# A change to a kernel

A Trainium2 kernel in raw Bass. Each change is traced through the code before it is run; then its result is given, and at the end why.

## The inputs

From the reference program:

~~~python
D_MODEL = 1024
BATCH = 1
SEQ = 1024
DEPTH = 1
PLE_DIM = 256
EPS = 1e-6
GLA_HEADS = 4
GLA_DK = 64
GLA_DV = 128
GLA_RANK = 16
GLA_TAU = 16.0
GLA_CHUNK = 64
GLA_WIDTH = GLA_HEADS * GLA_DV
NSA_HEADS = 8
NSA_KV_HEADS = 2
NSA_GROUP = NSA_HEADS // NSA_KV_HEADS
NSA_DH = 64
NSA_WIDTH = NSA_HEADS * NSA_DH
NSA_KVW = NSA_KV_HEADS * NSA_DH
CMP_LEN = 32
CMP_STRIDE = 16
CMP_HIDDEN = 2 * NSA_DH
SLC_BLOCK = 64
SLC_TOPN = 16
WINDOW = 512
Q_BLOCK = 128
N_BRANCH = 3
ROPE_THETA = 500000.0
ROPE_DIM = NSA_DH // 4
MIX_WIDTH = GLA_WIDTH + NSA_WIDTH
SPLIT_SIZES = [
    GLA_HEADS * GLA_DK,
    GLA_HEADS * GLA_DK,
    GLA_WIDTH,
    GLA_RANK,
    GLA_WIDTH,
    NSA_WIDTH,
    NSA_KVW, NSA_KVW,
    NSA_KVW, NSA_KVW,
    NSA_KVW, NSA_KVW,
    NSA_HEADS * N_BRANCH,
    NSA_WIDTH,
]
IN_WIDTH = int(sum(SPLIT_SIZES))
SPLIT_POINTS = [int(v) for v in np.cumsum(SPLIT_SIZES)[:-1]]
kernel_name = "hymba_gla_nsa_sandwich_ple"
_drawn_inputs = setup_inputs
def setup_inputs(seed: int = 0) -> dict:
    key = jax.random.key(seed)
    ks = jax.random.split(key, 24)
    f32 = jnp.float32
    def nrm(k, shape, scale):
        return jax.random.normal(k, shape, f32) * scale
    def gain(k, shape):
        return 1.0 + 0.01 * jax.random.normal(k, shape, f32)
    L = DEPTH
    return {
        "x": nrm(ks[0], (BATCH, SEQ, D_MODEL), 1.0),
        "p": nrm(ks[1], (DEPTH, BATCH, SEQ, PLE_DIM), 1.0),
        "pre_norm": gain(ks[2], (L, D_MODEL)),
        "w_in": nrm(ks[3], (L, D_MODEL, IN_WIDTH), D_MODEL ** -0.5),
        "gla_a_up": nrm(ks[4], (L, GLA_RANK, GLA_HEADS * GLA_DK), GLA_RANK ** -0.5),
        "gla_a_bias": nrm(ks[5], (L, GLA_HEADS * GLA_DK), 0.1),
        "gla_out_norm": gain(ks[6], (L, GLA_DV)),
        "cmp_pos_k": nrm(ks[7], (L, CMP_LEN, NSA_DH), 0.02),
        "cmp_w1_k": nrm(ks[8], (L, CMP_LEN * NSA_DH, CMP_HIDDEN), (CMP_LEN * NSA_DH) ** -0.5),
        "cmp_w2_k": nrm(ks[9], (L, CMP_HIDDEN, NSA_DH), CMP_HIDDEN ** -0.5),
        "cmp_pos_v": nrm(ks[10], (L, CMP_LEN, NSA_DH), 0.02),
        "cmp_w1_v": nrm(ks[11], (L, CMP_LEN * NSA_DH, CMP_HIDDEN), (CMP_LEN * NSA_DH) ** -0.5),
        "cmp_w2_v": nrm(ks[12], (L, CMP_HIDDEN, NSA_DH), CMP_HIDDEN ** -0.5),
        "w_out": nrm(ks[13], (L, MIX_WIDTH, D_MODEL), MIX_WIDTH ** -0.5),
        "post_norm": gain(ks[14], (L, D_MODEL)),
        "ple_proj": nrm(ks[15], (L, PLE_DIM, D_MODEL), PLE_DIM ** -0.5),
        "ple_gate": nrm(ks[16], (L, D_MODEL, D_MODEL), D_MODEL ** -0.5),
        "ple_norm": gain(ks[17], (L, D_MODEL)),
    }
def setup_inputs(seed=0):
    import zlib
    import numpy as np
    out = dict(_drawn_inputs(seed))
    spreads = {}
    factors = {'pre_norm': 4.432,
     'gla_out_norm': 46.924,
     'cmp_pos_k': 90.107,
     'cmp_pos_v': 157.159,
     'post_norm': 124.55,
     'ple_norm': 200.0,
     'gla_a_bias': 2.776}
    for name, (base, spread) in spreads.items():
        noise = np.random.default_rng([zlib.crc32(name.encode()), seed]).standard_normal(out[name].shape)
        drawn = base * np.exp(spread * noise) if base else spread * noise
        out[name] = __import__('jax').numpy.asarray(drawn.astype(out[name].dtype))
    for name, factor in factors.items():
        out[name] = (out[name] * factor).astype(out[name].dtype)
    return out
~~~

## The kernel

This version passes the check below. Parts that the changes do not touch are left out, as marked.

~~~python
from contextlib import ExitStack
import numpy as np
import concourse.bass as bass
from concourse import mybir
F32 = mybir.dt.float32
F32R = mybir.dt.float32r
BF16 = mybir.dt.bfloat16
U16 = mybir.dt.uint16
U32 = mybir.dt.uint32
ALU = mybir.AluOpType
ACT = mybir.ActivationFunctionType
P = 128
SEQ, DM = 1024, 1024
NT = SEQ // P
KD = DM // P
EPS = 1e-6
GH, GDK, GDV, RANK = 4, 64, 128, 16
NH, NKV, DH = 8, 2, 64
GRP = NH // NKV
CLEN, CSTR = 32, 16
NCMP = (SEQ - CLEN) // CSTR + 1
CROWS = SEQ // CSTR + NCMP
WINDOW = 512
WT = WINDOW // P + 1
ROT = DH // 4 // 2
THETA = 500000.0
PLE = 256
GQ, GK, GV_, GA, GZ_ = 0, 256, 512, 1024, 1040
NQ_, NKC, NKS, NG_, NZ_ = 1552, 2064, 2320, 2832, 2856
LEVELS = (2, 4, 8, 16, 32, 64, 128)
C_ID, C_COS, C_SIN, C_CCOS, C_CSIN, C_V31, C_HALF, C_ONE, C_HEAD = 0, 128, 192, 256, 264, 272, 273, 274, 275
C_END = 277
M_SLC, M_WIN, M_CMP = 0, SEQ, SEQ + WT * P
M_END = M_CMP + NCMP + 7 * 8 + 1
# ... lines 35 to 42 left out
    end = np.arange(P, dtype=np.float32) * CSTR + CLEN - 1
# ... lines 44 to 64 left out
def chunk_plan():
    return [("gqk", True, KD, 8, 512), ("gv", False, KD, 8, 512), ("kv3", False, KD, 8, 512),
            ("nq", False, KD, 8, 512), ("ag", True, KD, 6, 304), ("gz", False, KD, 8, 512),
            ("nz", True, KD, 8, 512),
            ("wo0", False, KD, 8, 512), ("wo1", False, KD, 8, 512),
            ("pg0", False, KD, 8, 512), ("pg1", False, KD, 8, 512),
            ("pp0", False, PLE // P, 8, 512), ("pp1", False, PLE // P, 8, 512)]
def build_program(nc, a):
# ... lines 73 to 76 left out
    RAW, SPLIT = 3, 3
# ... lines 78 to 80 left out
    def region(kb):
        at = used[0]
        used[0] += int(kb * 1024)
        return at
    def sb(name, shape, dt, at):
        return nc.alloc_sbuf_tensor_at(name, shape, dt, offset=at)
# ... lines 87 to 99 left out
    GQK = sb("gla_qkT", [P, 4, SEQ], F32, R3)
    GV = sb("gla_v", [P, NT, 512], F32, R3 + 16384)
    KSW = sb("rot_keys", [P, NT, 4, DH], F32, R4)
    AG = sb("gate_rank_T", [P, SEQ], F32, R4 + 8192)
    SG = sb("sigmoid_tmp", [P, 2, 512], F32, R4 + 8192)
    RT = sb("rot_tmp", [P, 3, 512], F32, R4 + 16384)
    VS = sb("v_hi_lo", [P, NT, 2, NKV, P], F32R, R5)
    XN = sb("x_tok", [P, NT, DM], F32, R6)
    NQ = sb("nsa_q", [P, NT, NH, DH], F32, R6)
    DC = sb("cmp_in", [P, 2, NKV, SEQ], F32, R6 + 16384)
    NZ = sb("nsa_zT", [P, 4, SEQ], F32, R6 + 16384)
    W1 = sb("cmp_w1", [P, 2, 16, P], F32, R7)
    GZ = sb("gla_z", [P, NT, 512], F32, R7)
    small = [R8]
    def sm(name, shape, dt=F32, size=4):
        n = size
        for s in shape[1:]:
            n *= s
        at = small[0]
        small[0] += (n + 31) // 32 * 32
        assert small[0] <= R8 + int(7.8 * 1024)
        return sb(name, shape, dt, at)
    CT = sm("consts", [P, C_END])
    gpre = sm("pre_gain", [P, KD])
    st = sm("stats", [P, 3, 8])
    GT = sm("gates", [P, NT, NH, 3])
    VC = sm("vc_hi_lo", [P, NKV, P], F32R)
    KCN = sm("kc_tok", [P, NKV, DH])
    NM = sm("neg_max", [P, 4 * 48])
    SU = sm("exp_sum", [P, 4 * 48])
    RG = sm("gate_over_sum", [P, 4 * 48])
    ident = CT[:, C_ID:C_ID + P]
    W2 = sm("cmp_w2", [P, 2, DH])
    PB = sm("cmp_pos", [P, 2, 16])
    HC = sb("cmp_h", [P, 2, P], F32, R6 + 16384)
    HCT = sb("cmp_hT", [P, 2, 128], F32, R6 + 17408)
    SC = sb("cmp_sig", [P, 2, P], F32, R6 + 18432 + 0)
    GAU = sb("gla_a_up", [P, 256], F32, R4 + 20480)
    GGN = sb("gla_gain", [P, GDV], F32, R4 + 21504)
    GBI = sb("gla_bias", [P, 2], F32, R4 + 22016)
    XB = sb("gla_x", [P, 2, 2, SEQ], F32, R1)
    GB = sb("gla_b", [P, 2, SEQ], F32, R4 + 12288)
    GLS = sb("gla_softplus", [P, 2, SEQ], F32, R6 + 16384)
    GLZ = sb("gla_log_decay", [P, 2, SEQ], F32, R6 + 24576)
    QTI = sb("gla_q_dec", [P, 2, SEQ], F32, R1 + 24576)
    KTI = sb("gla_k_dec", [P, 2, SEQ], F32, R1 + 32768)
    KTN = sb("gla_k_dec_tok", [P, NT, 256], F32, R1 + 40960)
    ATT = sb("gla_att", [P, NT, GH, P], F32, R1 + 49152)
    OG = sb("gla_o", [P, NT, 512], F32, R1)
    QP = [sb(f"gla_q_pairs{i}", [P, 2, NT, 2, P // 2], F32, at) for i, at in enumerate((R2 + 10240, R1 + 16384))]
    GM = sb("gla_masks", [P, len(LEVELS), P], F32, R2)
    DG = sb("gla_diag", [P, NT, GH], F32, R2 + 9728)
    GS = sb("gla_state", [P, 2, 2, P], F32, R2 + 4608)
    GBL = sb("gla_decay_last", [P, 2, NT], F32, R2 + 6656)
    GSS = sb("gla_ss", [P, 3, NT * GH], F32, R2 + 6784)
    GSQ = sb("gla_sq", [P, GH, P], F32, R2 + 10240)
    QS = sb("qT_hi_lo", [P, NH, SEQ], F32R, R1)
    K1 = sb("kT_hi_hi", [P, 4, SEQ], F32R, R1 + 32768)
    K2 = sb("kT_lo_lo", [P, 4, SEQ], F32R, R1 + 49152)
    PSL = sb("p_slc", [P, 2, GRP, SEQ], F32, R3)
    PWN = sb("p_win", [P, 2, GRP, WT * P], F32, R4)
    PCM = sb("p_cmp", [P, 2, GRP, 64], F32, R4 + 20480)
    PTh = sb("pT_hi", [P, 4, 512], F32R, R2)
    PTl = sb("pT_lo", [P, 4, 512], F32R, R2 + 8192)
    KC1 = sb("kcT_hi_hi", [P, NKV, 64], F32R, R2 + 16384)
    KC2 = sb("kcT_lo_lo", [P, NKV, 64], F32R, R2 + 16896)
    MK = sb("masks", [P, M_END], U16, R6)
    OB = sb("o_low_half", [64, 512], F32, R6 + 4096)
    OT = sb("o_sum", [P, 2, P], F32, R6 + 6144)
# ... lines 169 to 172 left out
    H = sb("h_tok", [P, NT, DM], F32, R1 + 32768)
    MIX = sb("mixed", [P, NT, DM], F32, R3)
    GPO = sb("post_gain", [P, DM], F32, R4)
    GPL = sb("ple_gain", [P, DM], F32, R4 + 4096)
    TMP = sb("out_tmp", [P, 2, DM], F32, R4 + 8192)
    HTh = sb("hT_hi", [P, KD, SEQ], F32R, R1)
    HTl = sb("hT_lo", [P, KD, SEQ], F32R, R6)
    GATE = sb("ple_gate_e", [P, NT, DM], F32, R3)
    PR = sb("p_tok", [P, NT, PLE], F32, R5)
    pTh = sb("pT_ple_hi", [P, 2, SEQ], F32R, R7)
    pTl = sb("pT_ple_lo", [P, 2, SEQ], F32R, R7 + 8192)
    PSUM = ctx.enter_context(nc.psum_tensor("psum", [P, 8, 512], F32))
    def bank(i):
        return PSUM[:, i, :]
    def sem(name):
        return ctx.enter_context(nc.semaphore(name))
# ... lines 189 to 197 left out
    s_sig, s_vhi, s_gain = sem("sigmoid_made"), sem("v_hi_made"), sem("gla_z_gained")
# ... lines 199 to 209 left out
    s_kdec, s_qdec, s_kt, s_ktn, s_ds, s_st, s_o, s_og = (
        sem("k_dec_made"), sem("q_dec_made"), sem("k_turned"), sem("k_tok"), sem("state_add"), sem("state_new"), sem("gla_out"), sem("gla_out_read"))
    s_oss, s_orms, s_gend = sem("gla_sumsq"), sem("gla_rms"), sem("gla_end")
    s_qtr, s_qhi, s_qlo = sem("qk_turned"), sem("qk_hi"), sem("qk_lo")
# ... lines 214 to 225 left out
    def reader(c, b):
        name = chunks[c][0]
        if name in plain:
            return "A" if b % 2 == 0 else "D"
        if name == "ag":
            return "A" if b in (0, 1, 2, 4) else "D"
        return "A" if name in ("pg0", "pg1") else "D"
# ... lines 233 to 239 left out
    def wait_read(eng, c, b):
        eng.wait_ge(s_eva if reader(c, b) == "A" else s_evd, read_count[c, b])
    def wait_chunk_read(eng, c, upto=None):
        last = {reader(c, b): b for b in range(chunks[c][3])}
        for b in last.values():
            wait_read(eng, c, b)
# ... lines 246 to 249 left out
    def wait_used(eng, i):
        c, k = piece[i]
        if k < chunks[c][2] - 1:
            eng.wait_ge(s_wused, used_count[i])
        else:
            eng.wait_ge(s_bank, bank0[c + 1])
    def raw_count(i):
        return sum(16 * (3 if chunks[piece[j][0]][0] == "ag" else 1) for j in range(i % RAW, i + 1, RAW))
    def halves(ap, z, first):
        v = ap.rearrange("p c (n z) -> p (c n) z", z=z)
        return v[:, :, 0:z // 2] if first else v[:, :, z // 2:z]
    def decay_queries(eng, lev, par):
        z, r = LEVELS[lev], slice(64 * par, 64 * par + 64)
        def second(ap):
            return ap.rearrange("p c (t n z) -> p (c t) n z", z=z, t=NT)[:, :, :, z // 2:z]
        out = QP[lev % 2][r].rearrange("p c t r (n z) -> p (c t) r n z", z=z // 2)[:, :, par]
        return eng.tensor_tensor(out, second(XB[r, lev % 2]), second(GQK[r, 0:2]), ALU.mult)
    qorder = [t for i in range(NT // 2) for t in (i, NT - 1 - i)]
    FP = 1000
    TRING, ORING = 2, 2
    steps = [(kv, qt, br) for kv in range(NKV) for qt in qorder for br in range(3)]
    def span(qt, br):
        if br == 0:
            return 0, NCMP
        n = qt + 1 if br == 1 else min(qt + 1, WT)
        return (qt + 1 - n) * P, n * P
    units = []
    first_unit = []
    for s, (kv, qt, br) in enumerate(steps):
# ... lines 279 to 282 left out
    def whole(u):
        return u % FP == FP - 1
    def lows(u):
        return sum(not whole(v) for v in range(u + 1))
    def attention_timeline():
        ops, after = {}, {}
        for s, step in enumerate(steps):
            nk = span(*step[1:])[1]
            for g in range(GRP):
                n = GRP * s + g
                ops["score", n] = "P", 0.83 * nk + 60, s
                after["score", n] = [("mask_max", n - 2)]
                ops["mask_max", n] = "V", 1.04 * nk + 120, s
                after["mask_max", n] = [("score", n), ("turn", first_unit[s - 5] - 1 if s >= 6 else -1)]
                ops["exponent", n] = "A", 0.83 * nk + 250, s
                after["exponent", n] = [("mask_max", n)]
                e = scaler[g]
                ops["scale" + e, n] = e if e != "P" else "G", {"V": 0.6, "A": 0.83, "P": 3.6}[e] * nk + 150, s
                after["scale" + e, n] = [("gate", s)]
            ops["gate", s] = "V", 250, s
            after["gate", s] = [("exponent", GRP * s + GRP - 1)]
        for u, (s, i) in enumerate(units):
            j = s // 3
            ops["turn", u] = "P", 430, s
            after["turn", u] = [("scale" + scaler[g], GRP * s + g) for g in range(GRP)] \
                + [("high", u - TRING), ("low", u - TRING)]
            ops["high", u] = "A", 600, s
            after["high", u] = [("turn", u), ("values", u - 4)]
            if not whole(u):
                ops["low", u] = "V", 600, s
                after["low", u] = [("high", u)]
            ops["values", u] = "P", 860 if whole(u) else 430, s
            after["values", u] = [("high", u), ("low", u), ("output", j - ORING)]
        for j in range(2 * NT):
            ops["half", j] = "A", 600, 3 * j + 2
            after["half", j] = [("values", first_unit[3 * j + 3] - 1), ("output", j - 1)]
            ops["output", j] = "V", 900, 3 * j + 2
            after["output", j] = [("half", j)]
        kinds = ["values", "half", "output", "low", "high", "turn", "gate", "scaleV", "scaleA", "scaleP",
                 "exponent", "mask_max", "score"]
        queue = {k: sorted(n for kind, n in ops if kind == k) for k in kinds}
        free, end, line = {"P": 0, "V": 0, "A": 0, "G": 0}, {}, []
        while len(line) < len(ops):
            best = None
            for rank, kind in enumerate(kinds):
                if not queue[kind]:
                    continue
                op = kind, queue[kind][0]
                deps = [d for d in after[op] if d in ops]
                if any(d not in end for d in deps):
                    continue
                eng, dur, s = ops[op]
                start = max([free[eng]] + [end[d] + 100 for d in deps])
                key = (start, s, rank)
                if best is None or key < best[0]:
                    best = key, op
            (start, _, _), op = best
            eng, dur, _ = ops[op]
            free[eng] = end[op] = start + dur
            queue[op[0]].pop(0)
            line.append(op)
        return line
    timeline = attention_timeline()
    scaled = {"V": s_normd, "A": s_norma, "P": s_norm}
    def probs(s):
        kv, qt, br = steps[s]
        return (PCM, PSL, PWN)[br][:, (s // 3) % 2]
    def spread(copy, b):
        n, half = divmod(b - 2, 2)
        ps, t0 = bank(b), half * 512
        for kv in range(NKV):
            src = ps[64 * kv:64 * kv + 64]
            copy(DC[0:64, n, kv, t0:t0 + 512], src)
            ins = copy(DC[64:128, n, kv, t0:t0 + 511], src[:, 1:512]) if t0 == 0 else \
                copy(DC[64:128, n, kv, t0 - 1:t0 + 511], src)
        return ins
    block = ctx.enter_context(nc.Block())
    @block.sync
    def _(sp):
        sp.dma_start(CT[:], a["consts"]).then_inc(s_const, 16)
        sp.dma_start(gpre[:], a["pre_norm"][0].rearrange("(k p) -> p k", p=P),
                     allow_slow_non_contiguous=True).then_inc(s_const, 16)
        for t in range(NT):
            sp.dma_start(XN[:, t], a["x"][0, t * P:(t + 1) * P, :]).then_inc(s_x[t], 16)
        def load_piece(i):
            c, k = piece[i]
            name = chunks[c][0]
            if i >= RAW:
                sp.wait_ge(s_wlo, i - RAW + 1)
            dst, s_in = raw[:, i % RAW], s_raw[i % RAW]
            rows = slice(k * P, (k + 1) * P)
            w = a["w_in"][0]
            if name == "ag":
                sp.dma_start(dst[:, 0:24], w[rows, NG_:NG_ + 24]).then_inc(s_in, 16)
                sp.dma_start(dst[:, 32:48], w[rows, GA:GA + RANK]).then_inc(s_in, 16)
                sp.dma_start(dst[:, 48:304], w[rows, NKC:NKC + 256]).then_inc(s_in, 16)
                return
            if name[:2] in ("wo", "pg", "pp"):
                w = {"wo": a["w_out"], "pg": a["ple_gate"], "pp": a["ple_proj"]}[name[:2]][0]
                col = 512 * int(name[2])
            else:
                col = {"gqk": GQ, "gv": GV_, "kv3": NKS, "nq": NQ_, "gz": GZ_, "nz": NZ_}[name]
            sp.dma_start(dst, w[rows, col:col + 512]).then_inc(s_in, 16)
        for i in range(piece0[1]):
            load_piece(i)
        for n, (w1, w2, pe) in enumerate((("cmp_w1_k", "cmp_w2_k", "cmp_pos_k"),
                                          ("cmp_w1_v", "cmp_w2_v", "cmp_pos_v"))):
            for l in range(16):
                sp.dma_start(W1[:, n, l], a[w1][0, l * P:(l + 1) * P, :]).then_inc(s_small, 16)
            sp.dma_start(W2[:, n], a[w2][0]).then_inc(s_small, 16)
            sp.dma_start(PB[:, n], a[pe][0].rearrange("(l a) d -> (a d) l", a=2),
                         allow_slow_non_contiguous=True).then_inc(s_small, 16)
        sp.dma_start(GAU[32:32 + RANK, :], a["gla_a_up"][0]).then_inc(s_small, 16)
        sp.dma_start(GBI[:], a["gla_a_bias"][0].rearrange("(c p) -> p c", p=P),
                     allow_slow_non_contiguous=True).then_inc(s_small, 16)
        sp.dma_start(GGN[:], a["gla_out_norm"][0].partition_broadcast(P)).then_inc(s_small, 16)
        for i in range(piece0[1], piece0[cidx["wo0"]]):
            load_piece(i)
        wait_used(sp, piece0[cidx["wo0"]] - 1)
        sp.dma_start(GM[:], a["gla_masks"].rearrange("p (l j) -> p l j", j=P)).then_inc(s_gm, 16)
        sp.wait_ge(s_qtr, 8)
        sp.dma_start(MK[:], a["masks"]).then_inc(s_mk, 16)
        sp.wait_ge(s_pv, len(units))
        for i in range(piece0[cidx["wo0"]], piece0[cidx["wo0"]] + RAW):
            load_piece(i)
        for t in range(NT):
            sp.dma_start(H[:, t], a["x"][0, t * P:(t + 1) * P, :]).then_inc(s_h, 16)
        sp.dma_start(GPO[:], a["post_norm"][0].partition_broadcast(P)).then_inc(s_gn, 16)
        sp.dma_start(GPL[:], a["ple_norm"][0].partition_broadcast(P)).then_inc(s_gn, 16)
        sp.dma_start(PR[:], a["p"][0, 0].rearrange("(t p) d -> p t d", p=P)).then_inc(s_pin, 16)
        for i in range(piece0[cidx["wo0"]] + RAW, len(piece)):
            load_piece(i)
        for t in range(NT):
            sp.wait_ge(s_eo, t + 1)
            sp.dma_start(a["out"][0, t * P:(t + 1) * P, :], H[:, t]).then_inc(s_out, 16)
        sp.wait_ge(s_out, 16 * NT)
    @block.tensor
    def _(pe):
        pe.wait_ge(s_const, 32)
        for half in range(2):
            pe.wait_ge(s_xn, 4 * half + 4)
            for k in range(KD):
                u = half * KD + k
# ... lines 426 to 463 left out
        def xt(k):
            return XTh[:, k], XTl[:, k]
# ... lines 466 to 510 left out
        for lev in range(len(LEVELS)):
            pe.wait_ge(s_dec_x, 2 * lev + 2)
            pe.wait_ge(s_dec_q, lev + 1)
            for t in range(NT):
# ... lines 515 to 520 left out
                mm.then_inc(s_lv, 1)
        pe.wait_ge(s_cp, NT * len(LEVELS))
        pe.wait_ge(s_kdec, 1)
        for w in range(4):
# ... lines 525 to 529 left out
        for t in range(NT):
# ... lines 531 to 537 left out
            if t >= 2:
                pe.wait_ge(s_og, t - 1)
            if t >= 1:
                pe.wait_ge(s_qdec, 1)
# ... lines 542 to 544 left out
                r = slice(64 * par, 64 * par + 64)
                out = bank(4 + 2 * (t % 2) + par)[:, ct * P:(ct + 1) * P]
                mm = pe.matmul(out, ATT[:, t, h], GV[:, t, h * P:(h + 1) * P],
                               start=True, stop=(t == 0))
                if t:
                    mm = pe.matmul(out, QTI[r, ct, t * P:(t + 1) * P], GS[r, t % 2, ct],
                                   start=False, stop=True)
            mm.then_inc(s_o, 1)
        pe.wait_ge(s_og, NT)
        pe.wait_ge(s_gend, NT)
        for u in range(13):
            if u >= 8:
                pe.wait_ge(s_qlo, u - 7)
            for i in range(4):
                t = 4 * (u % 2) + i
                if u < 8:
                    src = NQ[:, t, u // 2 * 2:u // 2 * 2 + 2].rearrange("p h d -> p (h d)")
                elif u < 12:
                    k = (u - 8) // 2 * 2
                    src = KSW[:, t, k:k + 2].rearrange("p h d -> p (h d)")
                if u < 12:
                    mm = pe.transpose(bank(u % 8)[:, i * P:(i + 1) * P], src, ident)
            if u == 12:
                mm = pe.transpose(bank(u % 8)[:, 0:NCMP], KCN[0:NCMP].rearrange("p h d -> p (h d)"),
                                  ident[0:NCMP, 0:NCMP])
            mm.then_inc(s_qtr, 1)
        pe.wait_ge(s_qlo, 13)
        def scores(n):
            s, g = divmod(n, GRP)
            kv, qt, br = steps[s]
            k0, nk = span(qt, br)
            if n >= 2:
                pe.wait_ge(s_ttr, n - 1)
            lhs = QS[:, kv * GRP + g, qt * P:(qt + 1) * P]
            for c0 in range(0, nk, 512):
                w = min(512, nk - c0) if br else NCMP + 1
                out = bank(n % 2 * 2 + c0 // 512)[:, 0:w]
                if br == 0:
                    kk = [KC1[:, kv], KC2[:, kv]]
                else:
                    ks = slice(k0 + c0, k0 + c0 + w)
                    kk = [K1[:, (br - 1) * NKV + kv, ks], K2[:, (br - 1) * NKV + kv, ks]]
                pe.matmul(out, lhs, kk[0], start=True, stop=False)
                mm = pe.matmul(out, lhs, kk[1], start=False, stop=True)
            mm.then_inc(s_qk, 1)
        def tile_made(u):
            if whole(u):
                pe.wait_ge(s_phi, u + 1)
            else:
                pe.wait_ge(s_plo, lows(u))
# ... lines 595 to 624 left out
        for kind, n in timeline:
# ... lines 626 to 639 left out
        def mixed(k):
            return (MGh[:, k], MGl[:, k]) if k < 4 else (MNh[:, k - 4], MNl[:, k - 4])
# ... lines 642 to 666 left out
    def _(act):
        chain = [0]
        def link(ins):
            chain[0] += 1
            ins.then_inc(s_a, 1)
            act.wait_ge(s_a, chain[0])
# ... lines 673 to 676 left out
        def split_hi(i):
            c, k = piece[i]
            w = chunks[c][4]
            act.wait_ge(s_raw[i % RAW], raw_count(i))
            if i >= SPLIT:
                wait_used(act, i - SPLIT)
            act.activation(Wh[:, i % SPLIT, 0:w], raw[:, i % RAW, 0:w], ACT.Copy).then_inc(s_whi, 1)
# ... lines 684 to 735 left out
        def softplus(n):
            if n == 0:
                act.wait_ge(s_z, 4)
                act.activation(GLS[:], GLZ[:], ACT.Abs).then_inc(s_soft, 1)
                return
            act.wait_ge(s_soft, n)
            if n == 1:
                act.activation(GLS[:], GLS[:], ACT.Exp, scale=-1.0).then_inc(s_soft, 1)
            else:
                act.activation(GLS[:], GLS[:], ACT.Ln, bias=1.0).then_inc(s_sp, 1)
        def chunk_work(c, start):
            for k in range(start, chunks[c][2]):
                split_hi(piece0[c] + k)
                if k == 1 and c > 0 and chunks[c - 1][0] not in ("ag", "nz"):
                    read_out(c - 1)
                if chunks[c][0] == "gz" and k in (2, 3, 4):
                    softplus(k - 2)
        for c in range(cidx["wo0"]):
            chunk_work(c, 2 if c == 0 else 0)
            if chunks[c][0] == "ag":
# ... lines 756 to 761 left out
                act.activation(VC[0:NCMP, :, 0:DH], bank(7)[0:NCMP, 0:P].rearrange("p (c d) -> p c d", c=2),
                               ACT.Copy).then_inc(s_cvh, 1)
        read_out(cidx["nz"])
        def decays_to_ends():
            act.activation(QTI[:], GB[:], ACT.Exp, scale=1.0 / 16).then_inc(s_dec_t, 1)
            act.activation(GBL[:], GB[:].rearrange("p c (t j) -> p c t j", j=P)[:, :, :, P - 1], ACT.Exp,
                           scale=1.0 / 16)
            act.wait_ge(s_ddk, 1)
            act.activation(KTI[:], KTI[:], ACT.Exp, scale=1.0 / 16).then_inc(s_dec_t, 1)
# ... lines 771 to 777 left out
        for w in range(4):
            act.wait_ge(s_kt, w + 1)
            act.activation(KTN[:, 2 * w:2 * w + 2].rearrange("p t c -> p (t c)"), bank(w),
                           ACT.Copy).then_inc(s_ktn, 1)
        for t in range(NT):
            act.wait_ge(s_o, t + 1)
            b = 4 + 2 * (t % 2)
            link(act.activation(OG[:, t].rearrange("p (c r d) -> p r c d", c=2, r=2),
                                PSUM[:, b:b + 2, 0:256].rearrange("p r (c d) -> p r c d", c=2), ACT.Copy))
            for h in range(GH):
                ins = act.activation(GSQ[:, h], OG[:, t, h * P:(h + 1) * P], ACT.Square,
                                     accum_out=GSS[:, 0, t * GH + h:t * GH + h + 1])
            ins.then_inc(s_og, 1)
        for u in range(13):
            act.wait_ge(s_qtr, u + 1)
            cols = slice(u % 2 * 512, u % 2 * 512 + 512)
            for par in range(2):
                ps = bank(u % 8)[64 * par:64 * par + 64]
                if u < 8:
                    ins = act.activation(QS[0:64, u // 2 * 2 + par, cols], ps, ACT.Copy)
                    continue
                for r in (slice(0, 64), slice(64, 128)):
                    if u < 12:
                        ins = act.activation(K1[r, (u - 8) // 2 * 2 + par, cols], ps, ACT.Copy)
                    else:
                        ins = act.activation(KC1[r, par, 0:NCMP], ps[:, 0:NCMP], ACT.Copy)
            ins.then_inc(s_qhi, 1)
        def exponent(n):
            s, g = divmod(n, GRP)
            kv, qt, br = steps[s]
            nk = span(qt, br)[1]
            act.wait_ge(s_ttr, n + 1)
            act.activation(probs(s)[:, g, 0:nk], probs(s)[:, g, 0:nk], ACT.Exp, bias=NM[:, n:n + 1],
                           scale=-1.0, accum_out=SU[:, n:n + 1]).then_inc(s_exp, 1)
        def tile_hi(u):
            s, i = units[u]
            n = min(P, span(*steps[s][1:])[1])
            act.wait_ge(s_pt, u + 1)
            if u >= 4:
                act.wait_ge(s_pv, u - 3)
            out = PTh[0:n, u % 4]
            act.activation(out.bitcast(F32) if whole(u) else out, bank(4 + u % TRING)[0:n],
                           ACT.Copy).then_inc(s_phi, 1)
        def output_half(j):
            act.wait_ge(s_pv, first_unit[3 * (j + 1)])
            if j:
                act.wait_ge(s_oev, j)
            act.activation(OB[:], bank(6 + j % ORING)[64:128], ACT.Copy).then_inc(s_ob, 1)
        def scale_act(n):
            s, g = divmod(n, GRP)
            nk = span(*steps[s][1:])[1]
            act.wait_ge(s_rg, s + 1)
            x = probs(s)[:, g, 0:nk]
            act.activation(x, x, ACT.Copy, scale=RG[:, n:n + 1]).then_inc(s_norma, 1)
        for kind, n in timeline:
            if kind == "exponent":
# ... lines 834 to 840 left out
        for u in range(8):
            act.wait_ge(s_mtr, u + 1)
            act.activation(MGh[:, u // 2, u % 2 * 512:u % 2 * 512 + 512], bank(u), ACT.Copy).then_inc(s_mhi, 1)
        act.wait_ge(s_nend, 2 * NT)
        for m in range(4):
            act.activation(MNh[:, m], NZ[:, m], ACT.Copy).then_inc(s_nhi, 1)
        chunk_work(cidx["wo0"], 0)
        chunk_work(cidx["wo1"], 0)
# ... lines 849 to 864 left out
    def _(pool):
        chain = [0]
        def link(ins):
            chain[0] += 1
            ins.then_inc(s_p, 1)
            pool.wait_ge(s_p, chain[0])
        def inverse_rms(mean_eps, out, total, n, width, done):
            pool.tensor_scalar(mean_eps, total, 1.0 / n, EPS, ALU.mult, ALU.add).then_inc(s_pow, 1)
            pow_count[0] += 1
            pool.wait_ge(s_pow, pow_count[0])
            pool.tensor_tensor(out, mean_eps, CT[:, C_HALF:C_HALF + 1].to_broadcast([P, width]),
                               ALU.pow).then_inc(done, 1)
        pow_count = [0]
        pool.wait_ge(s_const, 32)
        pool.wait_ge(s_a, NT // 2)
        pool.wait_ge(s_ssq_d, 4)
        inverse_rms(st[:, 1], st[:, 2], st[:, 0], DM, NT, s_rms)
        def split_lo(i):
            c, k = piece[i]
            w = chunks[c][4]
            pool.wait_ge(s_whi, i + 1)
            pool.tensor_tensor(Wl[:, i % SPLIT, 0:w], raw[:, i % RAW, 0:w],
                               Wh[:, i % SPLIT, 0:w].bitcast(F32), ALU.subtract).then_inc(s_wlo, 1)
        for i in range(piece0[cidx["nz"]] + 2):
            split_lo(i)
        pool.wait_ge(s_small, 16 * 39)
        for t in range(NT):
            wait_read(pool, cidx["gz"], t)
            pool.tensor_tensor(GZ[:, t].rearrange("p (h d) -> p h d", h=GH),
                               GZ[:, t].rearrange("p (h d) -> p h d", h=GH),
                               GGN[:].unsqueeze(1).to_broadcast([P, GH, GDV]), ALU.mult).then_inc(s_gain, 1)
            if t < 6:
                split_lo(piece0[cidx["nz"]] + 2 + t)
        for lev, z in enumerate(LEVELS):
            x = XB[:, lev % 2]
            pool.wait_ge(s_dec_e, lev + 1)
            pool.tensor_tensor(halves(x, z, True), halves(x, z, True), halves(GQK[:, 2:4], z, True),
                               ALU.mult).then_inc(s_dec_x, 1)
            if lev == 0:
                pool.wait_ge(s_qpz, 1)
            decay_queries(pool, lev, 0).then_inc(s_dec_x, 1)
            if lev == 4:
                pool.wait_ge(s_dec_t, 2)
                pool.tensor_tensor(KTI[:], KTI[:], GQK[:, 2:4], ALU.mult).then_inc(s_kdec, 1)
        pool.tensor_tensor(QTI[:], QTI[:], GQK[:, 0:2], ALU.mult).then_inc(s_qdec, 1)
        pool.wait_ge(s_og, NT)
        inverse_rms(GSS[:, 1], GSS[:, 2], GSS[:, 0], GDV, NT * GH, s_orms)
        for n in [n for kind, n in timeline if kind == "scaleP"]:
            s, g = divmod(n, GRP)
            nk = span(*steps[s][1:])[1]
            pool.wait_ge(s_rg, s + 1)
            pool.tensor_scalar(probs(s)[:, g, 0:nk], probs(s)[:, g, 0:nk], RG[:, n:n + 1], None,
                               ALU.mult).then_inc(s_norm, 1)
        for i in range(piece0[cidx["wo0"]], piece0[cidx["pg0"]] + 2):
            split_lo(i)
        pool.wait_ge(s_hss, NT)
        inverse_rms(st[:, 1], st[:, 2], st[:, 0], DM, NT, s_hr)
        for t in range(NT):
            pool.wait_ge(s_hm, t + 1)
            pool.wait_ge(s_h, 16 * NT)
            pool.tensor_tensor(H[:, t], H[:, t], TMP[:, t % 2], ALU.add).then_inc(s_hh, 1)
        for i in range(piece0[cidx["pg0"]] + 2, len(piece)):
            split_lo(i)
        pool.wait_ge(s_ess, NT)
        inverse_rms(st[:, 1], st[:, 2], st[:, 0], DM, NT, s_er)
        for t in range(NT):
            pool.wait_ge(s_em, t + 1)
            pool.tensor_tensor(H[:, t], H[:, t], TMP[:, t % 2], ALU.add).then_inc(s_eo, 1)
    @block.vector
    def _(dve):
        chain = [0]
        def link(ins):
            chain[0] += 1
            ins.then_inc(s_d, 1)
            dve.wait_ge(s_d, chain[0])
        dve.wait_ge(s_const, 32)
        for t in range(1, NT, 2):
# ... lines 942 to 944 left out
            dve.tensor_tensor_reduce(GV[:, 0:2].rearrange("p a b -> p (a b)"), XN[:, t], XN[:, t], 1.0, 0.0,
                                     ALU.mult, ALU.add, st[:, 0, t:t + 1]).then_inc(s_ssq_d, 1)
        dve.wait_ge(s_rms, 1)
        for t in range(NT):
            dve.wait_ge(s_x[t], 16)
            dve.tensor_scalar(XN[:, t], XN[:, t], st[:, 2, t:t + 1], None, ALU.mult).then_inc(s_xn, 1)
        for u in range(2 * KD):
            half, k = divmod(u, KD)
# ... lines 953 to 998 left out
            def like(t):
                size = 1
                for d in sh[1:]:
                    size *= d
                t = t[:, 0:size]
                return t.rearrange("p (a b c) -> p a b c", a=sh[1], b=sh[2]) if len(sh) == 4 \
                    else t.rearrange("p (a c) -> p a c", a=sh[1])
# ... lines 1006 to 1012 left out
        def raise_rank(ct):
            for half in range(2):
                dve.wait_ge(s_la, 2 * ct + half + 1)
                dve.tensor_scalar(GLZ[:, ct, half * 512:half * 512 + 512], bank(2 * ct + half),
                                  GBI[:, ct:ct + 1], None, ALU.add).then_inc(s_z, 1)
        def tables(w):
            sh = [P, NT, w, ROT]
            cos = CT[:, C_COS:C_COS + NT * ROT].rearrange("p (t r) -> p t r", t=NT)
            sin = CT[:, C_SIN:C_SIN + NT * ROT].rearrange("p (t r) -> p t r", t=NT)
            return cos.unsqueeze(2).to_broadcast(sh), sin.unsqueeze(2).to_broadcast(sh)
# ... lines 1023 to 1064 left out
        def level_diff(lev):
            z = LEVELS[lev]
            if lev >= 2:
                dve.wait_ge(s_lv, NT * (lev - 1))
            b2 = GB[:].rearrange("p c (n z) -> p (c n) z", z=z)
            dve.tensor_tensor(XB[:, lev % 2].rearrange("p c (n z) -> p (c n) z", z=z), b2,
                              b2[:, :, z // 2 - 1:z // 2].to_broadcast([P, 2 * SEQ // z, z]),
                              ALU.subtract).then_inc(s_dec_d, 1)
        level_diff(0)
        dve.tensor_tensor(ATT[:].rearrange("p t h q -> p (t h q)")[:, 0:2 * SEQ],
                          GQK[:, 0:2].rearrange("p c t -> p (c t)"),
                          GQK[:, 2:4].rearrange("p c t -> p (c t)"), ALU.mult).then_inc(s_prod, 1)
        for i in range(2):
            ins = dve.memset(QP[i][:].rearrange("p c t r j -> p (c t r j)"), 0.0)
# ... lines 1079 to 1081 left out
        dve.tensor_tensor(KTI[:].rearrange("p c (t j) -> p (c t) j", j=P),
                          b3[:, :, P - 1:P].to_broadcast([P, 2 * NT, P]), b3, ALU.subtract).then_inc(s_ddk, 1)
        dve.wait_ge(s_gm, 16)
        dve.wait_ge(s_qpz, 1)
# ... lines 1086 to 1098 left out
                u = lev * NT + t
                dve.wait_ge(s_lv, u + 1)
                dve.copy_predicated(
                    ATT[:, t].rearrange("p h (n z) -> p h n z", z=z)[:, :, :, z // 2:z],
                    mask.unsqueeze(1).to_broadcast([P, GH, P // z, z // 2]),
                    bank(u % 7)[:, 0:GH * P // 2].rearrange("p (h n z) -> p h n z", h=GH, z=z // 2)
                ).then_inc(s_cp, 1)
            if lev + 2 < len(LEVELS):
                level_diff(lev + 2)
        for t in range(NT - 1):
            dve.wait_ge(s_ds, t + 1)
            if t:
                dve.wait_ge(s_o, t)
                dve.wait_ge(s_st, t)
            for ct in range(2):
                for par in range(2):
                    r = slice(64 * par, 64 * par + 64)
                    new, add = GS[r, (t + 1) % 2, ct], bank(2 * (t % 2) + ct)[r, par * P:(par + 1) * P]
                    if t == 0:
                        ins = dve.tensor_copy(new, add)
                    else:
                        ins = dve.scalar_tensor_tensor(new, GS[r, t % 2, ct], GBL[r, ct, t:t + 1], add,
                                                       ALU.mult, ALU.add)
            ins.then_inc(s_st, 1)
        dve.wait_ge(s_orms, 1)
        for t in range(NT):
            dve.wait_ge(s_gain, t + 1)
            dve.wait_ge(s_og, t + 1)
            for h in range(GH):
                hs = slice(h * P, (h + 1) * P)
                i = t * GH + h
                ins = dve.scalar_tensor_tensor(GZ[:, t, hs], OG[:, t, hs], GSS[:, 2, i:i + 1], GZ[:, t, hs],
                                               ALU.mult, ALU.mult)
            ins.then_inc(s_gend, 1)
        for kc in (KC1, KC2):
            dve.memset(kc[:, :, NCMP:NCMP + 1].bitcast(F32), 0.0)
        for u in range(13):
            dve.wait_ge(s_qhi, u + 1)
            cols = slice(u % 2 * 512, u % 2 * 512 + 512)
            for par in range(2):
                ps = bank(u % 8)[64 * par:64 * par + 64]
                if u < 8:
                    h = u // 2 * 2 + par
                    ins = dve.tensor_tensor(QS[64:128, h, cols], ps, QS[0:64, h, cols].bitcast(F32),
                                            ALU.subtract)
                    continue
                for r in (slice(0, 64), slice(64, 128)):
                    if u < 12:
                        k = (u - 8) // 2 * 2 + par
                        ins = dve.tensor_tensor(K2[r, k, cols], ps, K1[r, k, cols].bitcast(F32), ALU.subtract)
                    else:
                        ins = dve.tensor_tensor(KC2[r, par, 0:NCMP], ps[:, 0:NCMP],
                                                KC1[r, par, 0:NCMP].bitcast(F32), ALU.subtract)
            ins.then_inc(s_qlo, 1)
        dve.wait_ge(s_mk, 16)
        def mask_max(n):
            s, g = divmod(n, GRP)
            kv, qt, br = steps[s]
            nk = span(qt, br)[1]
            m0 = {0: M_CMP + 7 * 8 - 8 * qt, 1: SEQ - nk, 2: M_WIN + WT * P - nk}[br]
            dve.wait_ge(s_qk, n + 1)
            if g == 0 and s >= 6:
                dve.wait_ge(s_pt, first_unit[s - 5])
            ps = PSUM[:, n % 2 * 2:n % 2 * 2 + 2].rearrange("p a b -> p (a b)")[:, 0:nk]
            dve.tensor_tensor_reduce(probs(s)[:, g, 0:nk], ps, MK[:, m0:m0 + nk].bitcast(BF16),
                                     -(DH ** -0.5), 3.0e38, ALU.add, ALU.min,
                                     NM[:, n:n + 1]).then_inc(s_ttr, 1)
        def gate_over_sum(s):
            kv, qt, br = steps[s]
            n = slice(GRP * s, GRP * s + GRP)
            dve.wait_ge(s_exp, GRP * (s + 1))
            link(dve.reciprocal(RG[:, n], SU[:, n]))
            dve.tensor_tensor(RG[:, n], RG[:, n], GT[:, qt, kv * GRP:(kv + 1) * GRP, br],
                              ALU.mult).then_inc(s_rg, 1)
        def scale_dve(n):
            s, g = divmod(n, GRP)
            nk = span(*steps[s][1:])[1]
            dve.wait_ge(s_rg, s + 1)
            x = probs(s)[:, g, 0:nk]
            dve.tensor_scalar(x, x, RG[:, n:n + 1], None, ALU.mult).then_inc(s_normd, 1)
        def tile_lo(u):
            s, i = units[u]
            n = min(P, span(*steps[s][1:])[1])
            dve.wait_ge(s_phi, u + 1)
            dve.tensor_tensor(PTl[0:n, u % 4], bank(4 + u % TRING)[0:n], PTh[0:n, u % 4].bitcast(F32),
                              ALU.subtract).then_inc(s_plo, 1)
        def output_tile(j):
            kv, qt, _ = steps[3 * j]
            dve.wait_ge(s_ob, j + 1)
            o = bank(6 + j % ORING)[0:64].rearrange("p (a r q) -> p a r q", a=2, r=2)
            ob = OB[:].rearrange("p (a r q) -> p a r q", a=2, r=2)
            for par in range(2):
                ins = dve.tensor_tensor(OT[64 * par:64 * par + 64], o[:, :, par], ob[:, :, par], ALU.add)
            ins.then_inc(s_oev, 1)
            dve.wait_ge(s_oev, j + 1)
            z = NZ[:, 2 * kv:2 * kv + 2, qt * P:(qt + 1) * P]
            dve.tensor_tensor(z, z, OT[:], ALU.mult).then_inc(s_nend, 1)
        for kind, n in timeline:
            if kind == "mask_max":
# ... lines 1198 to 1217 left out
        def sum_squares(x, t, done):
            if t >= 2:
                dve.wait_ge(done, t - 1)
            dve.tensor_tensor_reduce(TMP[:, t % 2], x, x, 1.0, 0.0, ALU.mult, ALU.add,
                                     st[:, 0, t:t + 1]).then_inc(done, 1)
# ... lines 1223 to 1254 left out
_INS = ["x", "p", "pre_norm", "w_in", "gla_a_up", "gla_a_bias", "gla_out_norm", "cmp_pos_k", "cmp_w1_k",
        "cmp_w2_k", "cmp_pos_v", "cmp_w1_v", "cmp_w2_v", "w_out", "post_norm", "ple_proj", "ple_gate",
        "ple_norm"]
def kernel(**inputs):
# ... lines 1259 to 1266 left out
    for n, v in named.items():
        arrays[f"in_{n}"] = v
        aps[n] = nc.dram_tensor(f"in_{n}", v.shape, _mybir.dt.from_np(v.dtype), kind="ExternalInput").ap()
    aps["out"] = nc.dram_tensor("out_0", (1, SEQ, DM), _mybir.dt.float32, kind="ExternalOutput").ap()
# ... lines 1271 to 1274 left out
~~~

## The check

Each version is built for the chip and then run in the instruction-level simulator with its race detector on. The run must end, and the outputs must be finite and agree with the reference within bounds. A version can fail by a data race, a semaphore race, a deadlock, NaN or inf, wrong values, a read of memory that it has not written, or a refusal by the build. The simulator fills memory that was never written with NaN and refuses most reads of bytes that still belong to an earlier tile. The race detector takes semaphore waits and drains, with what follows from them, as order. Queue order serves between TensorE's matmuls and transposes, except in the row-tile case below; on another engine it does not order a compute instruction's write after an earlier compute instruction's read, whatever the distance. It also counts as data races, when nothing orders them, two engines on one PSUM bank and 32-partition quadrant, reads included; two matmuls from different row tiles of one tiling mode into one bank and quadrant; and two Pool instructions in which different Q7 cores both read or both write the same 16 partitions, the cores being counted from each operand's start partition. A wait on an engine's compute instruction covers its earlier compute instructions. Most reads of SBUF or PSUM bytes last written under another tensor's name are refused, padding included.

## Change 1, to the kernel above

~~~diff
--- before.py
+++ after.py
@@ -344,6 +344,8 @@
         return line
     timeline = attention_timeline()
     scaled = {"V": s_normd, "A": s_norma, "P": s_norm}
+    stacks = [("k", h, half) for h in range(4) for half in range(2)] + [("c", 0, 0)] \
+        + [("q", h, half) for h in range(4) for half in range(2)]
     def probs(s):
         kv, qt, br = steps[s]
         return (PCM, PSL, PWN)[br][:, (s // 3) % 2]
@@ -400,7 +402,7 @@
             load_piece(i)
         wait_used(sp, piece0[cidx["wo0"]] - 1)
         sp.dma_start(GM[:], a["gla_masks"].rearrange("p (l j) -> p l j", j=P)).then_inc(s_gm, 16)
-        sp.wait_ge(s_qtr, 8)
+        sp.wait_ge(s_qtr, len(stacks))
         sp.dma_start(MK[:], a["masks"]).then_inc(s_mk, 16)
         sp.wait_ge(s_pv, len(units))
         for i in range(piece0[cidx["wo0"]], piece0[cidx["wo0"]] + RAW):
@@ -551,24 +553,28 @@
                                    start=False, stop=True)
             mm.then_inc(s_o, 1)
         pe.wait_ge(s_og, NT)
-        pe.wait_ge(s_gend, NT)
-        for u in range(13):
+        for u in range(len(stacks)):
+            kind, h, half = stacks[u]
             if u >= 8:
                 pe.wait_ge(s_qlo, u - 7)
+            if kind == "q":
+                pe.wait_ge(s_gend, NT)
             for i in range(4):
-                t = 4 * (u % 2) + i
-                if u < 8:
-                    src = NQ[:, t, u // 2 * 2:u // 2 * 2 + 2].rearrange("p h d -> p (h d)")
-                elif u < 12:
-                    k = (u - 8) // 2 * 2
-                    src = KSW[:, t, k:k + 2].rearrange("p h d -> p (h d)")
-                if u < 12:
-                    mm = pe.transpose(bank(u % 8)[:, i * P:(i + 1) * P], src, ident)
-            if u == 12:
-                mm = pe.transpose(bank(u % 8)[:, 0:NCMP], KCN[0:NCMP].rearrange("p h d -> p (h d)"),
-                                  ident[0:NCMP, 0:NCMP])
+                t = 4 * half + i
+                if kind == "q":
+                    mm = pe.transpose(bank(u % 8)[:, i * P:(i + 1) * P],
+                                      NQ[:, t, 2 * h:2 * h + 2].rearrange("p h d -> p (h d)"), ident)
+                elif kind == "k":
+                    for r in (slice(0, 64), slice(64, 128)):
+                        mm = pe.matmul(bank(u % 8)[r, i * P:(i + 1) * P], KSW[:, t, h], ident,
+                                       start=True, stop=True)
+            if kind == "c":
+                for kv in range(NKV):
+                    for r in (slice(0, 64), slice(64, 128)):
+                        mm = pe.matmul(bank(u % 8)[r, kv * 64:kv * 64 + NCMP], KCN[0:NCMP, kv],
+                                       ident[0:NCMP, 0:NCMP], start=True, stop=True)
             mm.then_inc(s_qtr, 1)
-        pe.wait_ge(s_qlo, 13)
+        pe.wait_ge(s_qlo, len(stacks))
         def scores(n):
             s, g = divmod(n, GRP)
             kv, qt, br = steps[s]
@@ -788,19 +794,17 @@
                 ins = act.activation(GSQ[:, h], OG[:, t, h * P:(h + 1) * P], ACT.Square,
                                      accum_out=GSS[:, 0, t * GH + h:t * GH + h + 1])
             ins.then_inc(s_og, 1)
-        for u in range(13):
+        for u, (kind, h, half) in enumerate(stacks):
             act.wait_ge(s_qtr, u + 1)
-            cols = slice(u % 2 * 512, u % 2 * 512 + 512)
-            for par in range(2):
-                ps = bank(u % 8)[64 * par:64 * par + 64]
-                if u < 8:
-                    ins = act.activation(QS[0:64, u // 2 * 2 + par, cols], ps, ACT.Copy)
-                    continue
-                for r in (slice(0, 64), slice(64, 128)):
-                    if u < 12:
-                        ins = act.activation(K1[r, (u - 8) // 2 * 2 + par, cols], ps, ACT.Copy)
-                    else:
-                        ins = act.activation(KC1[r, par, 0:NCMP], ps[:, 0:NCMP], ACT.Copy)
+            cols, ps = slice(half * 512, half * 512 + 512), bank(u % 8)
+            if kind == "q":
+                for par in range(2):
+                    ins = act.activation(QS[0:64, 2 * h + par, cols], ps[64 * par:64 * par + 64], ACT.Copy)
+            elif kind == "k":
+                ins = act.activation(K1[:, h, cols], ps, ACT.Copy)
+            else:
+                ins = act.activation(KC1[:, :, 0:NCMP], ps[:, 0:P].rearrange("p (c j) -> p c j", c=2)[:, :, 0:NCMP],
+                                     ACT.Copy)
             ins.then_inc(s_qhi, 1)
         def exponent(n):
             s, g = divmod(n, GRP)
@@ -907,8 +911,10 @@
                 pool.wait_ge(s_dec_t, 2)
                 pool.tensor_tensor(KTI[:], KTI[:], GQK[:, 2:4], ALU.mult).then_inc(s_kdec, 1)
         pool.tensor_tensor(QTI[:], QTI[:], GQK[:, 0:2], ALU.mult).then_inc(s_qdec, 1)
-        pool.wait_ge(s_og, NT)
-        inverse_rms(GSS[:, 1], GSS[:, 2], GSS[:, 0], GDV, NT * GH, s_orms)
+        for t in range(NT):
+            pool.wait_ge(s_og, t + 1)
+            ts = slice(GH * t, GH * t + GH)
+            inverse_rms(GSS[:, 1, ts], GSS[:, 2, ts], GSS[:, 0, ts], GDV, GH, s_orms)
         for n in [n for kind, n in timeline if kind == "scaleP"]:
             s, g = divmod(n, GRP)
             nk = span(*steps[s][1:])[1]
@@ -1105,6 +1111,15 @@
                 ).then_inc(s_cp, 1)
             if lev + 2 < len(LEVELS):
                 level_diff(lev + 2)
+        def scale_output(t):
+            dve.wait_ge(s_orms, t + 1)
+            dve.wait_ge(s_gain, t + 1)
+            for h in range(GH):
+                hs = slice(h * P, (h + 1) * P)
+                i = t * GH + h
+                ins = dve.scalar_tensor_tensor(GZ[:, t, hs], OG[:, t, hs], GSS[:, 2, i:i + 1], GZ[:, t, hs],
+                                               ALU.mult, ALU.mult)
+            ins.then_inc(s_gend, 1)
         for t in range(NT - 1):
             dve.wait_ge(s_ds, t + 1)
             if t:
@@ -1120,35 +1135,25 @@
                         ins = dve.scalar_tensor_tensor(new, GS[r, t % 2, ct], GBL[r, ct, t:t + 1], add,
                                                        ALU.mult, ALU.add)
             ins.then_inc(s_st, 1)
-        dve.wait_ge(s_orms, 1)
-        for t in range(NT):
-            dve.wait_ge(s_gain, t + 1)
-            dve.wait_ge(s_og, t + 1)
-            for h in range(GH):
-                hs = slice(h * P, (h + 1) * P)
-                i = t * GH + h
-                ins = dve.scalar_tensor_tensor(GZ[:, t, hs], OG[:, t, hs], GSS[:, 2, i:i + 1], GZ[:, t, hs],
-                                               ALU.mult, ALU.mult)
-            ins.then_inc(s_gend, 1)
+            if t >= 1:
+                scale_output(t - 1)
+        scale_output(NT - 2)
+        scale_output(NT - 1)
         for kc in (KC1, KC2):
             dve.memset(kc[:, :, NCMP:NCMP + 1].bitcast(F32), 0.0)
-        for u in range(13):
+        for u, (kind, h, half) in enumerate(stacks):
             dve.wait_ge(s_qhi, u + 1)
-            cols = slice(u % 2 * 512, u % 2 * 512 + 512)
-            for par in range(2):
-                ps = bank(u % 8)[64 * par:64 * par + 64]
-                if u < 8:
-                    h = u // 2 * 2 + par
-                    ins = dve.tensor_tensor(QS[64:128, h, cols], ps, QS[0:64, h, cols].bitcast(F32),
-                                            ALU.subtract)
-                    continue
-                for r in (slice(0, 64), slice(64, 128)):
-                    if u < 12:
-                        k = (u - 8) // 2 * 2 + par
-                        ins = dve.tensor_tensor(K2[r, k, cols], ps, K1[r, k, cols].bitcast(F32), ALU.subtract)
-                    else:
-                        ins = dve.tensor_tensor(KC2[r, par, 0:NCMP], ps[:, 0:NCMP],
-                                                KC1[r, par, 0:NCMP].bitcast(F32), ALU.subtract)
+            cols, ps = slice(half * 512, half * 512 + 512), bank(u % 8)
+            if kind == "q":
+                for par in range(2):
+                    ins = dve.tensor_tensor(QS[64:128, 2 * h + par, cols], ps[64 * par:64 * par + 64],
+                                            QS[0:64, 2 * h + par, cols].bitcast(F32), ALU.subtract)
+            elif kind == "k":
+                ins = dve.tensor_tensor(K2[:, h, cols], ps, K1[:, h, cols].bitcast(F32), ALU.subtract)
+            else:
+                ins = dve.tensor_tensor(KC2[:, :, 0:NCMP],
+                                        ps[:, 0:P].rearrange("p (c j) -> p c j", c=2)[:, :, 0:NCMP],
+                                        KC1[:, :, 0:NCMP].bitcast(F32), ALU.subtract)
             ins.then_inc(s_qlo, 1)
         dve.wait_ge(s_mk, 16)
         def mask_max(n):
~~~

### Trace

1. The hunks, in order.
- A list `stacks` is added: 8 "k" entries (h 0..3, half 0..1), one "c", 8 "q", so 17 units.
- SP: the masks load (`MK`, at R6) waits `s_qtr` for 17 instead of 8.
- PE: `s_gend` is waited only from "q" units. Keys are turned by `pe.matmul` against `ident` into both 64-partition halves of `bank(u % 8)`, queries still by transposes. The final wait is `s_qlo` 17.
- ACT: evacuation follows `stacks`, with one copy over 128 partitions for K1 and one for KC1.
- Pool: `inverse_rms` runs per t on 4 columns of GSS, and `s_orms` reaches 8.
- DVE: `scale_output(t)` is interleaved in the state loop, and the old loop with its `s_og` wait goes.
- DVE: K2, KC2 and QS low parts follow `stacks`.

2. Masks load. NQ holds 8*8*64*4 = 16384 bytes at R6. M_END = 1024+640+63+56+1 = 1784, so MK takes 3568 bytes there. Does the load overwrite queries that are still unread? Queries are units 9..16, and `sp.wait_ge(s_qtr, len(stacks))` needs all 17 increments, the last on the final query transpose. TensorE matmuls complete in program order, so all reads of NQ are over. DVE reaches `dve.wait_ge(s_mk, 16)` only after its own 17 units, which need nothing from MK. There is no cycle.

3. Key arithmetic. A matmul gives lhsT.T @ rhs. `KSW[:, t, h]` is [128, 64] and `ident` is [128, 128], so the result is [64, 128], the turned keys, in partitions 0..63 and again 64..127. M = 64 at column start 64 is a legal tile. Four values of i with t = 4*half+i fill 512 columns, one bank. The old code put `KSW[:, t, k+par]` into `K1[r, k+par]` for both r. The new `K1[:, h, cols]` holds the same values. Multiplying by one and adding zeros changes nothing.

4. Compressed keys. `KCN[0:63, kv]` with `ident[0:63, 0:63]` gives [64, 63] at columns kv*64..kv*64+62. The read is `"p (c j) -> p c j", c=2` on 128 columns, cut to 0:63, so columns 63 and 127 are not read. KC1 and KC2 column 63 still get the memsets placed before the loop. `scores` then reads 64 columns, all written.

5. Accumulate bits and tiles. Each matmul has `start=True`, which clears only bits over the bank's written quadrants, and data in other columns stays. Nothing accumulates, so up to eight starts in one bank are harmless. Could the pairs be different row tiles? Both r variants contract over the same rows from partition 0; they differ in column tile only, and touch different quadrants.

6. PSUM without the early `s_gend`. Unit 0 writes bank 0 while DVE may still be scaling outputs. Who last reads banks 0..3? The state loop, `bank(2 * (t % 2) + ct)`, at t = 6 banks 0 and 1, then `s_st` 7. PE's t = 7 matmul reads `GS[r, 1, ct]`, written by that step. The lines where PE would wait on `s_st` are left out; that matmul is correct only if it waits for this state, and the diff touches none of those lines. Scaling reads only SBUF: OG, GSS, GZ. Banks 4..7 were read by ACT, and `pe.wait_ge(s_og, NT)` remains. Level results in `bank(u % 7)` closed earlier at `s_cp`.

7. Bank reuse in the stacks. Unit 8 waits `s_qlo` 1, unit 9 waits 2, unit 16 waits 9. DVE's unit v waits `s_qhi` v+1, so DVE's read of a bank follows ACT's, and the next PE write follows both. Within one bank the engines are never together.

8. SBUF overlays. K1 (R1+32768, 16384 bytes) lies over KTI and KTN; K2 lies over ATT. Is a reader of those still active when unit 0 is evacuated? KTI and KTN were read by PE matmuls before unit 0, and Pool's product in KTI was closed by `s_kdec`. ATT is read by PE's output matmuls, complete before unit 0's increment. QS (R1, 32768 bytes) lies over OG, which DVE now reads late. QS is written only for "q" units, whose PE instructions follow `pe.wait_ge(s_gend, NT)`. ACT's write follows through `s_qtr`.

9. KC1 moves ahead of the queries. R2+16384 lies inside QP[0] (R2+10240..R2+18432). PE's level matmuls read QP, and DVE's `s_cp` for all levels was waited for before. GSQ ends at R2+12288, GSS at R2+7168, so nothing live is touched. PTh over GSS is written only after scores, which follow `s_gend`.

10. Who wrote KSW and KCN before PE reads them, now that `s_gend` no longer stands first? Pool's printed code writes neither. `rotate` is partly left out. If DVE writes them before the level loop, `pe.wait_ge(s_cp, NT * len(LEVELS))` covers it, since that wait is on later DVE instructions. DVE's span between that loop and the stacks is printed in full and holds no key write. ACT writes, if any, come before `s_og`. So the order is still there.

11. Pool. For t = 0, `ts` is 0:4, for t = 7 it is 28:32. `to_broadcast([P, 4])` matches [P, 4]. GSS[:, 0, ts] comes from four Squares, the last carrying `s_og`, whose wait covers the earlier ones. ACT's later accumulators land in other columns. `inverse_rms` waits `s_pow` between its two instructions. All operands start at partition 0, so each core keeps its partitions.

12. DVE's dropped waits. The old loop waited `s_gain`, `s_og` and, once, `s_orms`. Now `s_orms` t+1 follows Pool's wait on `s_og` t+1, which covers ACT's write of OG[:, t], so order is transitive. `s_gain` is kept. GZ and OG both start in quadrant 0.

13. Does interleaving close a cycle? At t = 1 DVE has waited `s_o` 1, emits `s_st` 2, then `scale_output(0)` needs `s_orms` 1, from `s_og` 1, from `s_o` 1: already met. At t = 6, `s_st` 7 is issued before `scale_output(5)` needs `s_o` 6. After the loop, scaling 6 and 7 needs `s_o` 7 and 8, which need states 6 and 7, both made. Pool issues `s_qdec` before its RMS loop. PE's key units wait on no scaling until unit 8's `s_qlo`, and DVE gets there after scaling 7, which rests on `s_og` 8 and on `s_gain` 8, which Pool issues before its RMS loop. It closes.

14. State updates. The next iteration still begins with `dve.wait_ge(s_st, t)`, so GS written by the preceding iteration is visible in spite of the interleaved scaling. GS reuse is guarded by `s_o` t.

15. Low parts. `K2[:, h, cols]` takes one PSUM and one SBUF input, both at partition 0; KC2 likewise, [P, 2, 63] on all operands. The query form keeps the old operands: PSUM at 64, QS at 0. Only one SBUF tensor input exists, so the quadrant hazard the Trainium skill's VectorE page gives for two SBUF inputs does not arise.

16. Weighing. No fault was found. The riskiest new access is the key matmul into banks 0..3 before scaling has ended. The dependence of output 7 on state 7 closes it for the banks, and `if kind == "q": pe.wait_ge(s_gend, NT)` closes the matching SBUF risk for OG under QS. What remains is doubt about left-out waits. The forecast is a pass.

Verdict before the run: it passes the check (chance of passing: 88 in 100).

### Result

The version passed the check.

## Why change 1 passed

A near version was refused by the build:

~~~text
AssertionError: matmul: the stationary operand (lhsT) lowers to [[2048, 128], [0, 2], [1, 64]], which must be a [K, M] pattern with exactly one free dimension (got 3 dims including the partition dim); slice or rearrange lhsT so its free dims merge (the compiler back end: "RHS AP can only have one free dimension")
  line 1274, in kernel: build_program(nc, aps)
  line 421, in build_program: @block.tensor
  line 569, in _: mm = pe.transpose(bank(u % 8)[:, i * P:(i + 1) * P], src, ident)
~~~

From that version to this one:

~~~diff
--- before.py
+++ after.py
@@ -563,13 +563,15 @@
                 t = 4 * half + i
                 if kind == "q":
-                    src = NQ[:, t, 2 * h:2 * h + 2]
+                    mm = pe.transpose(bank(u % 8)[:, i * P:(i + 1) * P],
+                                      NQ[:, t, 2 * h:2 * h + 2].rearrange("p h d -> p (h d)"), ident)
                 elif kind == "k":
-                    src = KSW[:, t, h].unsqueeze(1).to_broadcast([P, 2, DH])
-                if kind != "c":
-                    mm = pe.transpose(bank(u % 8)[:, i * P:(i + 1) * P], src, ident)
+                    for r in (slice(0, 64), slice(64, 128)):
+                        mm = pe.matmul(bank(u % 8)[r, i * P:(i + 1) * P], KSW[:, t, h], ident,
+                                       start=True, stop=True)
             if kind == "c":
                 for kv in range(NKV):
-                    src = KCN[0:NCMP, kv].unsqueeze(1).to_broadcast([NCMP, 2, DH])
-                    mm = pe.transpose(bank(u % 8)[:, kv * 64:kv * 64 + NCMP], src, ident[0:NCMP, 0:NCMP])
+                    for r in (slice(0, 64), slice(64, 128)):
+                        mm = pe.matmul(bank(u % 8)[r, kv * 64:kv * 64 + NCMP], KCN[0:NCMP, kv],
+                                       ident[0:NCMP, 0:NCMP], start=True, stop=True)
             mm.then_inc(s_qtr, 1)
         pe.wait_ge(s_qlo, len(stacks))
~~~

The change could most easily have broken in how the keys get onto both partition halves. The message states the deciding rule: the stationary operand must be "a [K, M] pattern with exactly one free dimension".

In the near version the "k" units took `KSW[:, t, h].unsqueeze(1).to_broadcast([P, 2, DH])` as `src`. It lowered to `[[2048, 128], [0, 2], [1, 64]]`. The 2048 matches a KSW row of 8*4*64 elements (an NQ row has 4096), so the refused operand is the key one. A step of 0 beside a step of 1 cannot merge into one dimension, and the first stack is a "k" unit, so the build stopped there.

The passing version repeats the instruction instead of the operand: `for r in (slice(0, 64), slice(64, 128))` with `KSW[:, t, h]`, one free dimension of 64, written to `bank(u % 8)[r, ...]`. `KCN[0:NCMP, kv]` is likewise [63, 64]. The near version's "c" operand was not run. Both copies come from the same rows and differ only in column tile and quadrant, and each has `start=True`, so nothing accumulates.

The ordering also holds: `pe.wait_ge(s_gend, NT)` still precedes every "q" unit, so QS cannot overwrite OG while DVE reads it.

On a chip. No chip run of this version is shown, and a pass in the simulator leaves that open.

The trace in hindsight. The forecast was right. Step 3 comes nearest to the deciding point: it gives `KSW[:, t, h]` as [128, 64] and follows both copies into K1. It never names the rule on the stationary operand's free dimensions, so the place where the near version was refused was passed without that test. Steps 8 and 13 close the moved `s_gend` wait and the interleaved scaling.

No step that the verdict rests on is false. Step 15 is loose: it puts the query's PSUM operand at 64, but `ps[64 * par:64 * par + 64]` starts at 0 for `par` 0, and its conclusion stands either way. Step 6 rested on the left-out lines where PE would wait on `s_st`, and step 10 on the unseen writer of KSW and KCN. The pass settles both doubts for the simulator only.

To carry over. When a change duplicates data through a matmul or transpose, write out the stationary operand's access pattern and check that its free dimensions merge into one; a zero-step broadcast beside a unit step does not.
